# A change to a kernel

A Trainium2 kernel in raw Bass. Each change is traced through the code before it is run; then its result is given, and at the end why.

## The inputs

From the reference program:

~~~python
D_MODEL = 1024
BATCH = 1
SEQ = 128
DEPTH = 2
DEC_BATCH = 1
DEC_SEQ = 512
PAST_LEN = 128
GRID_W = 64
N_MIXERS = 2
N_MLA = (DEPTH + 1) // 2
N_CONV = DEPTH // 2
N_HEADS = 8
Q_LORA = 512
KV_LORA = 256
QK_NOPE = 128
QK_ROPE = 64
QK_DIM = QK_NOPE + QK_ROPE
V_DIM = 128
ROPE_THETA = 10000.0
CONV_WIDTH = 31
CONV_PAD = (CONV_WIDTH - 1) // 2
D_FF = ((8 * D_MODEL // 3 + 255) // 256) * 256
Q_BLOCK = 128
EPS = 1e-6
kernel_name = "hybrid_mla_conformer_diffusion_step"
_drawn_inputs = setup_inputs
def setup_inputs(seed: int = 0) -> dict:
    key = jax.random.key(seed)
    ks = iter(jax.random.split(key, 64))
    f32 = jnp.float32
    def w(shape, fan_in, mult=1.0):
        return jax.random.normal(next(ks), shape, f32) * (mult * fan_in ** -0.5)
    def gain(shape):
        return 1.0 + 0.02 * jax.random.normal(next(ks), shape, f32)
    def bias(shape):
        return 0.01 * jax.random.normal(next(ks), shape, f32)
    D = D_MODEL
    return {
        "x_prompt": jax.random.normal(next(ks), (BATCH, SEQ, D), f32),
        "x_sample": jax.random.normal(next(ks), (DEC_BATCH, DEC_SEQ, D), f32),
        "cache_ckv": jax.random.normal(next(ks), (DEC_BATCH, N_MLA, PAST_LEN, KV_LORA), f32),
        "cache_kpe": jax.random.normal(next(ks), (DEC_BATCH, N_MLA, PAST_LEN, QK_ROPE), f32),
        "c": jax.random.normal(next(ks), (DEC_BATCH, D), f32),
        "c_ctx": jax.random.normal(next(ks), (D,), f32),
        "w_mod": w((DEPTH, D, 6 * D), D, 0.5),
        "b_mod": bias((DEPTH, 6 * D)),
        "norm_mix": gain((DEPTH, D)),
        "norm_ffn": gain((DEPTH, D)),
        "mla_w_dq": w((N_MLA, D, Q_LORA), D),
        "mla_q_norm": gain((N_MLA, Q_LORA)),
        "mla_w_uq": w((N_MLA, Q_LORA, N_HEADS * QK_DIM), Q_LORA),
        "mla_w_dkv": w((N_MLA, D, KV_LORA + QK_ROPE), D),
        "mla_kv_norm": gain((N_MLA, KV_LORA)),
        "mla_w_ukv": w((N_MLA, KV_LORA, N_HEADS * (QK_NOPE + V_DIM)), KV_LORA),
        "mla_q_hnorm": gain((N_MLA, QK_DIM)),
        "mla_k_hnorm": gain((N_MLA, QK_DIM)),
        "mla_w_o": w((N_MLA, N_HEADS * V_DIM, D), N_HEADS * V_DIM),
        "conv_w_pw1": w((N_CONV, D, 2 * D), D),
        "conv_b_pw1": bias((N_CONV, 2 * D)),
        "conv_w_dw": w((N_CONV, CONV_WIDTH, D), CONV_WIDTH),
        "conv_b_dw": bias((N_CONV, D)),
        "conv_ln_g": gain((N_CONV, D)),
        "conv_ln_b": bias((N_CONV, D)),
        "conv_w_pw2": w((N_CONV, D, D), D),
        "conv_b_pw2": bias((N_CONV, D)),
        "ffn_w_gate": w((DEPTH, D, D_FF), D),
        "ffn_w_up": w((DEPTH, D, D_FF), D),
        "ffn_w_down": w((DEPTH, D_FF, D), D_FF),
    }
def setup_inputs(seed=0):
    import zlib
    import numpy as np
    out = dict(_drawn_inputs(seed))
    spreads = {}
    factors = {'cache_ckv': 6.065,
     'cache_kpe': 8.0,
     'b_mod': 4.171,
     'norm_mix': 2.968,
     'norm_ffn': 6.611,
     'mla_q_norm': 8.0,
     'mla_kv_norm': 2.949,
     'mla_q_hnorm': 8.0,
     'mla_k_hnorm': 8.0,
     'conv_b_pw1': 64.0,
     'conv_b_dw': 52.423,
     'conv_ln_g': 64.0,
     'conv_ln_b': 64.0,
     'conv_b_pw2': 64.0}
    for name, (base, spread) in spreads.items():
        noise = np.random.default_rng([zlib.crc32(name.encode()), seed]).standard_normal(out[name].shape)
        drawn = base * np.exp(spread * noise) if base else spread * noise
        out[name] = __import__('jax').numpy.asarray(drawn.astype(out[name].dtype))
    for name, factor in factors.items():
        out[name] = (out[name] * factor).astype(out[name].dtype)
    return out
~~~

## The kernel

This version passes the check below. Parts that the changes do not touch are left out, as marked.

~~~python
from contextlib import ExitStack
import numpy as np
import concourse.bass as bass
from concourse import mybir
P = 128
F32 = mybir.dt.float32
F32R = mybir.dt.float32r
I32 = mybir.dt.int32
ALU = mybir.AluOpType
ACT = mybir.ActivationFunctionType
CTX, LAT = 128, 512
TOK = CTX + LAT
PAST = 128
KEYS = CTX + PAST + LAT
D = 1024
KT = D // P
HALF = TOK // 2
HEADS, NOPE, ROPE, VD = 8, 128, 64, 128
QK = NOPE + ROPE
QL, KVL = 512, 256
QLT, KVT = QL // P, KVL // P
FF = 2816
FT = FF // P
TAPS, PAD = 31, 15
# ... lines 25 to 33 left out
QT = TOK // P
NKT = KEYS // P
# ... lines 36 to 41 left out
V1 = {"b_mod": 0, "norm_mix": 96, "norm_ffn": 112}
# ... lines 43 to 47 left out
def rope_tables():
# ... lines 49 to 53 left out
    cos = np.concatenate([np.cos(ar), np.cos(ar), np.cos(ac), np.cos(ac)], axis=1).T
    sin = np.concatenate([np.sin(ar), np.sin(ar), np.sin(ac), np.sin(ac)], axis=1).T
    rot = np.zeros((P, P), np.float32)
    q = ROPE // 4
    for b in range(0, P, ROPE // 2):
        for i in range(q):
# ... lines 60 to 68 stand in the diff
HOLD = 12
LAST_DOWN = (1, len(DOWN_K) - 1)
Y_GROUPS = ((0, 4), (4, 7), (7, 8))
# ... lines 72 to 78 stand in the diff
    o += [("qn", 0), ("rb", "ck"), ("pe", 0), "kpstat", ("kn", 0), "kprot", "ctxout", ("rot", 0), ("hstat", 0), ("v", 0), ("rk", 0)]
    for h in range(HEADS):
        o += [("s", h, t) for t in range(QT)]
        more = h + 1 < HEADS
# ... lines 83 to 92 stand in the diff
    def ffn(l):
        r = norm(f"ffn{l}")
        for step, (kind, a, _) in enumerate(ffn_steps()):
            mh = [("mh", step - 1)] if l == 0 and step else []
            if kind == "pair":
# ... lines 98 to 119 left out
def program(nc, x_prompt, x_sample, cache_ckv, cache_kpe, c, c_ctx, w_mod, b_mod, norm_mix, norm_ffn,
# ... lines 121 to 127 left out
    with ctx:
# ... lines 129 to 134 left out
        def sb(name, shape, at, dt=F32):
            return nc.alloc_sbuf_tensor_at(name, shape, dt, offset=at)
        R_X, R_HH, R_HL = region(KT * TOK * 4), region(KT * TOK * 4), region(KT * TOK * 4)
        R_HID = region(2 * HID_SLOTS * TOK * 4)
        R_RAW, R_WH, R_WL = region(2 * UNIT * 4), region(2 * UNIT * 4), region(2 * UNIT * 4)
        R_MOD = region(2 * 1024 * 4)
        R_T = [region(TOK * 4) for _ in range(8)]
        R_P, R_PE = region(4 * TOK * 4 + CTX * 4), region(2 * TOK * 4)
        X = sb("X", [P, KT, TOK], R_X)
        HH = sb("HH", [P, KT, TOK], R_HH, F32R)
        HL = sb("HL", [P, KT, TOK], R_HL, F32R)
        HIDH = sb("HIDH", [P, HID_SLOTS, TOK], R_HID, F32R)
        HIDL = sb("HIDL", [P, HID_SLOTS, TOK], R_HID + HID_SLOTS * TOK * 4, F32R)
        RAW = sb("RAW", [P, 2, UNIT], R_RAW)
        WH = sb("WH", [P, 2, UNIT], R_WH, F32R)
# ... lines 150 to 159 stand in the diff
        TMP = [sb(f"TMP{i}", [P, TOK], R_T[2 + i]) for i in range(2)]
        ACTV = [sb(f"ACTV{i}", [P, TOK], R_T[4 + i]) for i in range(2)]
        SCALED = [TMP[0], TMP[1], SQ[0]]
        LNSQ = [SQ[0], SQ[1], TMP[0], TMP[1]]
        SUM = sb("SUM", [P, TOK], R_T[6])
        RSTD = sb("RSTD", [P, TOK], R_T[7])
        XROWS = sb("XROWS", [P, QT, D], R_HID)
        CROWS = sb("CROWS", [P, KVL + P], R_P)
        TAPROWS = sb("TAPROWS", [TAPS, D], R_P + 2048)
        CQH = sb("CQH", [P, QLT, TOK], R_HID, F32R)
        CQL = sb("CQL", [P, QLT, TOK], R_HID + 10240, F32R)
        CKH = sb("CKH", [P, KVT, KEYS], R_HID + 20480, F32R)
        CKL = sb("CKL", [P, KVT, KEYS], R_HID + 26624, F32R)
# ... lines 173 to 180 left out
        KPSQ = sb("KPSQ", [P, KEYS], R_P + 5120)
        ROPET = sb("ROPET", [P, LAT], R_P + 8192)
        KPRAW = sb("KPRAW", [P, KEYS], R_PE)
        ROPEQ = sb("ROPEQ", [P, LAT], R_T[6] + KEYS * 4)
        RK = sb("RK", [P, KEYS], R_T[6])
        KSQ = sb("KSQ", [P, KEYS], R_T[0])
# ... lines 187 to 199 left out
        QSQ, PEG = TMP[1], TMP[0]
        PESQ = sb("PESQ", [P, TOK], R_MOD + 5376)
# ... lines 202 to 204 left out
        DIAGN = sb("DIAGN", [P, QT, P], R_T[4])
# ... lines 206 to 218 left out
        def small(name, shape, dt=F32):
            n = 4
            for s in shape[1:]:
                n *= s
            at = region((n + 31) // 32 * 32)
            return sb(name, shape, at, dt)
        EYE = small("EYE", [P, P])
        ROT = small("ROT", [P, P])
        ONES = small("ONES", [P, P])
# ... lines 228 to 234 stand in the diff
        GQK = small("GQK", [P, 1])
        RS = small("RS", [P, 4, 12])
        RSI = small("RSI", [P, 12], I32)
        KPSS = small("KPSS", [P, NKT])
        RQ = [small(f"RQ{i}", [P, QT]) for i in range(2)]
        LNSS = small("LNSS", [P, QT])
        HST = small("HST", [P, 12])
        MAX8 = small("MAX8", [P, QT])
        NB8 = small("NB8", [P, QT])
# ... lines 244 to 248 left out
        def sem(name):
            if name not in sems:
                sems[name] = ctx.enter_context(nc.semaphore(name))
            return sems[name]
        mm_done = sem("mm_done")
# ... lines 254 to 256 left out
        mods_landed = [sem(f"mods_landed{i}") for i in range(MOD_SLOTS)]
        moda_landed = [sem(f"moda_landed{i}") for i in range(ROW_SLOTS)]
        bgw_landed = [sem(f"bgw_landed{i}") for i in range(BG_SLOTS)]
        def tile2(name):
            s = T[name] % 4
            return PS[:, 2 * s:2 * s + 2, :]
        def free_of(name):
            return tile_read[T[name] % 4]
        def filled(eng, name):
            eng.wait_ge(mm_done, T[name] + 1)
        def was_read(eng, name):
            eng.wait_ge(free_of(name), T[name] // 4 + 1)
        def tap_done(eng, n):
            i = max(t for t in range(KT) if TAP0[t] <= n)
            j = n - TAP0[i]
            if j == PE_TAPS[i] - 1:
                filled(eng, ("cv", i))
            else:
# ... lines 275 to 284 stand in the diff
            return w[:, c0:c0 + n].rearrange("(k p) n -> p k n", p=P)
        units = []
        def full(kt, w, c0):
            return (kt * 256, [(lambda r, kt=kt: r[:, 0:kt * 256].rearrange("p (k n) -> p k n", k=kt), cols(w, c0))])
        for m in range(0, QLT, 2):
            units.append((("dq", m), *full(KT, w_dq[0], m * P)))
        units.append((("dkv", 0), *full(KT, w_dkv[0], 0)))
        dup = [(lambda r, i=i: r[:, 0:KT * P].rearrange("p (k n) -> p k n", k=KT)[:, :, i * ROPE:(i + 1) * ROPE],
                cols(w_dkv[0], KVL, ROPE)) for i in range(2)]
# ... lines 294 to 333 left out
        NORMS, DIAGS, nsum, ndiag = {}, {}, 0, 0
# ... lines 335 to 341 left out
        for n, tiles in (("mix0", KT), ("cq", QLT), ("ck", KVT), ("ffn0", KT), ("mix1", KT), ("ln", KT), ("ffn1", KT)):
# ... lines 343 to 345 left out
        n_vec, n_late = [0], [0]
        block = ctx.enter_context(nc.Block())
        @block.sync
        def _(sp):
            def vec(dst, src):
                sp.dma_start(dst, src).then_inc(sem("vec_landed"), 16)
                n_vec[0] += 16
            def late(dst, src):
                sp.dma_start(dst, src).then_inc(sem("late_landed"), 16)
                n_late[0] += 16
            rows = lambda a: a.rearrange("(r p) -> r p", p=P)
            flat = lambda a: a.rearrange("l n -> (l n)")
            sp.dma_start(EYE[:], const["eye"]).then_inc(sem("eye_landed"), 16)
# ... lines 359 to 372 left out
            late(CROWS[:, 0:KVL], cache_ckv[0, 0])
            for i in range(2):
                late(CROWS[:, KVL + i * ROPE:KVL + (i + 1) * ROPE], cache_kpe[0, 0])
            for i, (name, _, pieces) in enumerate(units):
                if name == ("head", 0):
                    filled(sp, "mods")
                    sp.dma_start(COS[:], const["cos"]).then_inc(sem("rope_landed"), 16)
                    sp.dma_start(SIN[:], const["sin"]).then_inc(sem("rope_landed"), 16)
                if name == ("wo", 0):
# ... lines 382 to 387 stand in the diff
                    was_read(sp, "ctxout")
                    sp.dma_start(new_ckv[0, 0], CKOUT[:, 0:KVL]).then_inc(sem("stored"), 16)
                    sp.dma_start(new_kpe[0, 0], CKOUT[:, KVL:]).then_inc(sem("stored"), 16)
            for a, b in Y_GROUPS:
                was_read(sp, ("y", b - 1))
                ys = slice(a * P, b * P)
                sp.dma_start(y_prompt[0][:, ys], YROWS[:, 0, ys]).then_inc(sem("y_stored"), 16)
                sp.dma_start(y_sample[0].rearrange("(t p) d -> p t d", p=P)[:, :, ys], YROWS[:, 1:QT, ys]).then_inc(sem("y_stored"), 16)
            sp.wait_ge(sem("stored"), 32)
# ... lines 397 to 407 stand in the diff
                    row_used(pool, i - ROW_SLOTS)
                j, k = divmod(i, KT)
                pool.dma_start(MODA[i % ROW_SLOTS][:], w_mod[0, k * P:(k + 1) * P, 2 * D + j * 512:2 * D + (j + 1) * 512]).then_inc(moda_landed[i % ROW_SLOTS], 16)
            filled(pool, ("o", HEADS - 1, 2))
            pool.wait_ge(sem("stored"), 32)
            def half_rows(i):
                j, k = divmod(i, KT)
                l, c0 = divmod(FIRST_BG * D + j * 512, 6 * D)
                pool.dma_start(BGW[i % BG_SLOTS][:], w_mod[l, k * P:(k + 1) * P, c0:c0 + 512]).then_inc(bgw_landed[i % BG_SLOTS], 16)
# ... lines 417 to 433 left out
            for k in range(KT // 2):
                pool.wait_ge(sem("sq_made"), SQ_BASE["ln"] + 2 * k + 2)
                a, b = LNSQ[2 * k % 4][:], LNSQ[2 * k % 4 + 1][:]
                nc.gpsimd.tensor_tensor(a, a, b, ALU.add).then_inc(sem("ln_pair"), 1)
        @block.tensor
        def _(pe):
            mm = nc.tensor.matmul
            n_unit = [0]
            def begin(name):
                n = T[name]
                if n >= 4:
                    pe.wait_ge(tile_read[n % 4], n // 4)
                return tile2(name)
# ... lines 447 to 498 left out
            def stat(n, before=0, after=0):
# ... lines 500 to 507 left out
            def spread(name, diags, first):
                ps = begin(name)
                for t, d in enumerate(diags):
                    pe.wait_ge(sem("diag_ready"), first + t + 1)
                    ins = mm(ps[:, t // 3, (t % 3) * P:(t % 3 + 1) * P], ONES[:], d, start=True, stop=True)
                ins.then_inc(mm_done, 1)
            diagn = [DIAGN[:, t, :] for t in range(QT)]
            tr = nc.tensor.transpose
            pe.wait_ge(sem("eye_landed"), 16)
            pe.wait_ge(sem("vec_landed"), n_vec[0])
            pe.wait_ge(sem("ones_set"), 1)
            ps = begin("vec")
            tr(ps[:, 0, 0:P], ROWS[:], EYE[:])
            tr(ps[:, 0, P:P + NV2], ROWS2[:], EYE[0:NV2, 0:NV2]).then_inc(mm_done, 1)
            pe.wait_ge(sem("x_landed"), 32)
            for k in range(KT):
                ps = begin(("x", k))
                for t in range(QT):
# ... lines 526 to 558 stand in the diff
                w = unit_begin(("dq", m))
                if m == 0:
                    pair([("dq", 0), ("dq", 1)], w, HH, HL, h_wait(APPLY["mix0"]))
                    continue
                for j in range(2):
# ... lines 564 to 578 left out
            def rotate_keys():
                ps = begin("kprot")
                pe.wait_ge(sem("kpg_ready"), 1)
                mm(ps[:, 0, :], ROT[:], KPSQ[:, KEYS - LAT:KEYS], start=True, stop=True).then_inc(mm_done, 1)
            def cache_rows():
# ... lines 584 to 586 left out
                tr(ps[:, 0, KVL:KVL + ROPE], KPRAW[0:ROPE, 0:CTX], EYE[0:ROPE, 0:ROPE]).then_inc(mm_done, 1)
            def queries(h):
                w = unit_begin(("head", h))
                product(("qn", h), w, 0, QLT, P, CQH, CQL).then_inc(mm_done, 1)
                if h == 0:
                    spread(("rb", "ck"), diagn, DIAGS["ck"])
                if h % 2 == 0:
                    product(("pe", h), w, 1024, QLT, P, CQH, CQL).then_inc(mm_done, 1)
            def keys(h):
                s = U[("head", h)] % 2
                product(("kn", h), (WH[:, s, :], WL[:, s, :]), 512, KVT, 256, CKH, CKL, n=KEYS // 2).then_inc(mm_done, 1)
            def rotate_queries(h):
                if h % 2 == 0:
# ... lines 600 to 637 stand in the diff
            def values(h):
                s = U[("head", h)] % 2
                ps = begin(("v", h))
                for t in range(NKT):
                    o = ps[:, t // 3, (t % 3) * P:(t % 3 + 1) * P]
                    for k in range(KVT):
# ... lines 644 to 649 left out
            def scores(h, t):
                ps = begin(("s", h, t))
                lo, hi = (0, ROPE) if h % 2 == 0 else (ROPE, P)
# ... lines 653 to 660 left out
            def turn(h, t):
                ps = begin(("pt", h, t))
                pe.wait_ge(sem("prob_ready"), QT * h + t + 1)
                if t == 0:
                    tr(ps[:, 0, 0:P], PROBC[:], EYE[:]).then_inc(mm_done, 1)
# ... lines 666 to 688 left out
            pe.wait_ge(sem("ck_ready"), KVT)
# ... lines 690 to 696 left out
            for h in range(HEADS):
# ... lines 698 to 700 left out
                for t in range(QT):
                    scores(h, t)
                more = h + 1 < HEADS
                if more:
                    queries(h + 1)
# ... lines 706 to 714 stand in the diff
                if h < N_ROWS:
                    turn_rows(h)
                if more:
                    values(h + 1)
                    key_spread(h + 1)
# ... lines 720 to 828 left out
        def _(act):
# ... lines 830 to 832 left out
            def round_units(upto):
                while n_hi[0] <= min(upto, len(units) - 1):
                    u = n_hi[0]
                    act.wait_ge(raw_landed[u % 2], landed[u])
                    if u >= 2:
                        filled(act, unit_last[u - 2])
                    n = units[u][1]
                    A(WH[:, u % 2, 0:n], RAW[:, u % 2, 0:n], ACT.Copy).then_inc(hi_done, 1)
                    n_hi[0] += 1
            def square(norm, m, src, tiles=KT):
# ... lines 843 to 847 left out
                A(dst, src, ACT.Square).then_inc(sem("sq_made"), 1)
            def spread_copy(name, dst, n):
# ... lines 850 to 852 left out
                A(dst[:, 3 * P:n * P], ps[:, 1, 0:(n - 3) * P], ACT.Copy).then_inc(free_of(name), 1)
            def apply(norm, l, half):
                for k in range(KT):
                    act.wait_ge(sem("t_ready"), KT * APPLY[norm] + k + 1)
                    for a, b, s in SEGS:
                        ins = A(HH[:, k, a:b], SCALED[k % 3][:, a:b], ACT.Identity,
                                bias=MODV[:, l, s, 24 * half + k:24 * half + k + 1])
                    ins.then_inc(sem("part_hi"), 1)
# ... lines 861 to 880 stand in the diff
                    round_units(U[("dq", m)] + 1)
                filled(act, ("dq", m))
                square("cq", m, tile2(("dq", m))[:, :, 0:HALF], QLT)
                A(row2(CQRAW[:, m, :]), tile2(("dq", m))[:, :, 0:HALF], ACT.Copy).then_inc(free_of(("dq", m)), 1)
            round_units(U[("dkv", 0)] + 1)
            for m in range(KVT):
                filled(act, ("dkv", m))
                square("ck", m, tile2(("dkv", m))[:, :, 0:HALF], KVT)
                A(row2(CKRAW[:, m, :]), tile2(("dkv", m))[:, :, 0:HALF], ACT.Copy).then_inc(free_of(("dkv", m)), 1)
            spread_copy(("rb", "cq"), RSTD, QT)
            round_units(U[("dkv", 2)] + 1)
            for m in range(QLT):
                act.wait_ge(sem("cq_t"), m + 1)
                A(CQH[:, m, :], TMP[m % 2][:], ACT.Copy).then_inc(sem("cq_hi"), 1)
            n = ("dkv", KVT)
            filled(act, n)
            for bank, a, b, t, s in PSEGS:
                to = t if s == 0 else t + PAST
# ... lines 899 to 905 stand in the diff
                n = ("qn", h)
                filled(act, n)
                if h == 0:
                    filled(act, ("rb", "ck"))
                A(row2(QNH[:]), tile2(n)[:, :, 0:HALF], ACT.Copy, scale=GQK[:, 0:1])
                A(row2(QSQ[:]), tile2(n)[:, :, 0:HALF], ACT.Square).then_inc(sem("qn_hi"), 1)
                if h % 2 == 0:
                    n = ("pe", h)
                    filled(act, n)
                    A(row2(PESQ[:]), tile2(n)[:, :, 0:HALF], ACT.Square).then_inc(sem("pe_sq"), 1)
            def keys(h):
# ... lines 917 to 920 left out
                A(k2(KNH[:]), tile2(n)[:, :, 0:KEYS // 2], ACT.Copy).then_inc(sem("kn_hi"), 1)
                if h % 2 == 0:
                    act.wait_ge(sem("q_rotated"), h // 2 + 1)
                    A(QPH[:], PEG[:], ACT.Copy).then_inc(sem("qp_hi"), 1)
            def values(h):
                n = ("v", h)
                filled(act, n)
                A(VH[:].rearrange("p (b j) v -> p b (j v)", b=2), tile2(n)[:, :, 0:3 * P], ACT.Copy).then_inc(sem("v_hi"), 1)
            def round_output(k):
                was_read(act, ("o", k, 2))
                A(OH[:, k, :], O[:, k, :], ACT.Copy).then_inc(sem("o_hi"), 1)
            queries(0)
            spread_copy(("rb", "ck"), RSTD, QT)
            for m in range(KVT):
                act.wait_ge(sem("ck_t"), m + 1)
                A(CKH[:, m, 0:CTX], CKRAW[:, m, 0:CTX], ACT.Copy)
                A(CKH[:, m, CTX + PAST:KEYS], CKRAW[:, m, CTX:TOK], ACT.Copy).then_inc(sem("ck_hi"), 1)
            act.wait_ge(sem("kp_rotated"), 1)
            A(KPH[:], KPSQ[:], ACT.Copy).then_inc(sem("kp_hi"), 1)
            keys(0)
            filled(act, "ctxout")
            A(CKOUT[:], tile2("ctxout")[:, 0, 0:KVL + ROPE], ACT.Copy).then_inc(free_of("ctxout"), 1)
            values(0)
            spread_copy(("rk", 0), RK, NKT)
            for h in range(HEADS):
# ... lines 946 to 952 left out
                for t in range(QT):
                    n = ("pt", h, t)
                    filled(act, n)
                    if t == 0:
                        A(PTCH[:], tile2(n)[:, 0, 0:P], ACT.Copy).then_inc(sem("pt_hi"), 1)
                    else:
                        g, c0 = (t - 1) // 2, (t - 1) % 2 * P
                        for bank, k0, k1 in ((0, 0, 3), (1, 3, 5)):
                            ins = A(PTH[:, g, k0:k1, c0:c0 + P],
                                    tile2(n)[:, bank, 0:(k1 - k0) * P].rearrange("p (k q) -> p k q", q=P), ACT.Copy)
                        ins.then_inc(sem("pt_hi"), 1)
                if h + 1 < HEADS:
                    keys(h + 1)
                else:
                    round_units(U[("wo", 0)])
                    for k in range(HEADS - 1):
# ... lines 969 to 975 stand in the diff
                    a, b = ((0, CTX), (CTX, CTX + 256), (CTX + 256, TOK))[g]
                    A(O[:, h, a:b], tile2(n)[:, 0, 0:b - a], ACT.Copy).then_inc(free_of(n), 1)
                if h + 1 < HEADS:
                    values(h + 1)
                    spread_copy(("rk", h + 1), RK, NKT)
# ... lines 981 to 987 left out
            def half_scale(l, steps):
                for i in range(n_bg[0], n_bg[0] + steps * (l == 0)):
                    act.wait_ge(sem("bgw_first"), i + 1)
                    w = BGW[i % BG_SLOTS][:]
                    A(w, w, ACT.Copy, scale=SC[:, i % KT, 1:2]).then_inc(sem("bgw_scaled"), 1)
                n_bg[0] += steps * (l == 0)
            def ffn(l):
# ... lines 995 to 997 left out
                for kind, a, f0 in ffn_steps():
                    if kind == "pair":
                        round_units(U[("gate", l, a)] + 1)
                        half_scale(l, 2)
                        for j in range(2):
# ... lines 1003 to 1006 left out
                            A(row2(ACTV[j][:]), tile2(n)[:, :, 0:HALF], ACT.Silu).then_inc(free_of(n), 1)
                        round_units(U[("up", l, a)] + 1)
                        half_scale(l, 2)
                        for j in range(2):
                            was_read(act, ("up", l, a + j))
                            A(HIDH[:, (a + j) % HID_SLOTS, :], TMP[j][:], ACT.Copy).then_inc(sem("hid_hi"), 1)
# ... lines 1013 to 1023 left out
            def output_copy(k):
# ... lines 1025 to 1028 left out
                ins.then_inc(free_of(n), 1)
            ffn(0)
            A(WTH[:], WTAP[:], ACT.Copy).then_inc(sem("wth_ready"), 1)
            spread_copy(("rb", "mix1"), RSTD, QT)
            apply("mix1", 1, 0)
            def tap_diagonals(i):
                for j in range(PE_TAPS[i]):
# ... lines 1036 to 1039 left out
                    A(TDL[:, n % DIAG_SLOTS, :], EYE[:], ACT.Copy, scale=WTL[:, i, j:j + 1]).then_inc(sem("tap_lo"), 1)
            def gated(i):
                was_read(act, ("a", i))
                A(GPH[i % 2][:], GP[i % 2][:], ACT.Copy).then_inc(sem("gp_hi"), 1)
# ... lines 1044 to 1046 left out
            for i in range(KT):
# ... lines 1048 to 1051 left out
                c0 = V2["b_pw1"] + KT + i
                A(row2(ACTV[i % 2][:]), tile2(n)[:, :, 0:HALF], ACT.Sigmoid, bias=VT2[:, c0:c0 + 1]).then_inc(free_of(n), 1)
# ... lines 1054 to 1064 left out
            for k in range(KT):
# ... lines 1066 to 1068 left out
                c0 = V2["ln_b"] + k
                A(ACTV[k % 2][:], SCALED[k % 3][:], ACT.Silu, bias=VT2[:, c0:c0 + 1]).then_inc(sem("swish"), 1)
                act.wait_ge(sem("swish"), k + 1)
                A(HH[:, k, :], ACTV[k % 2][:], ACT.Copy).then_inc(sem("part_hi"), 1)
# ... lines 1073 to 1080 left out
        def _(dve):
# ... lines 1082 to 1087 left out
            def split_units(upto):
                while n_lo[0] <= min(upto, len(units) - 1):
                    u = n_lo[0]
                    dve.wait_ge(hi_done, u + 1)
                    n = units[u][1]
                    V.tensor_tensor(WL[:, u % 2, 0:n], RAW[:, u % 2, 0:n], WH[:, u % 2, 0:n].bitcast(F32),
                                    ALU.subtract).then_inc(lo_done, 1)
                    n_lo[0] += 1
            def add_sum(m, a, b):
                if n_add[0] and m > 1:
                    dve.wait_ge(sem("sq_added"), n_add[0])
                V.tensor_tensor(SUM[:], a if m == 1 else SUM[:], b, ALU.add).then_inc(sem("sq_added"), 1)
# ... lines 1100 to 1105 left out
            def rsqrt(n):
                link(V.tensor_scalar(RSI[:, 0:n], RS[:, 0, 0:n].bitcast(I32), 1, None, ALU.arith_shift_right))
                link(V.tensor_scalar(RS[:, 1, 0:n].bitcast(I32), RSI[:, 0:n], -1.0, 1597463007.0, ALU.mult, ALU.add))
                for _ in range(3):
# ... lines 1110 to 1112 left out
                    link(V.scalar_tensor_tensor(out=RS[:, 1, 0:n], in0=RS[:, 3, 0:n], scalar=1.5, in1=RS[:, 1, 0:n],
                                                op0=ALU.add, op1=ALU.mult))
            def norm(n, dim):
                filled(dve, ("stat", n))
                s = ("stat", n)
                V.tensor_scalar(RS[:, 0, 0:QT], tile2(s)[:, 0, 0:QT], 1.0 / dim, EPS, ALU.mult, ALU.add).then_inc(free_of(s), 1)
                was_read(dve, s)
                inverse_root()
            def inverse_root():
# ... lines 1122 to 1139 stand in the diff
                                                     in1=VT1[:, g0:g0 + KT], op0=ALU.add, op1=ALU.mult)
                    link(ins)
            def half_steps(l, steps):
                for i in range(n_bg[0], n_bg[0] + steps * (l == 0)):
                    j, k = divmod(i, KT)
# ... lines 1145 to 1158 left out
            def apply(norm_name, l, half):
# ... lines 1160 to 1169 left out
                for k in range(KT):
# ... lines 1171 to 1175 left out
                    for a, b, s in SEGS:
                        ins = V.scalar_tensor_tensor(out=HL[:, k, a:b], in0=SCALED[k % 3][:, a:b],
                                                     scalar=MODV[:, l, s, 24 * half + k:24 * half + k + 1],
                                                     in1=HH[:, k, a:b].bitcast(F32), op0=ALU.add, op1=ALU.subtract)
                    ins.then_inc(sem("h_ready"), 1)
            def residual(n, m, l, which):
                filled(dve, n)
                for bank, a, b, t, s in PSEGS:
                    g = MODV[:, l, s, 8 * which + m:8 * which + m + 1]
# ... lines 1185 to 1191 stand in the diff
            V.tensor_copy(VT2[:], ps[:, 0, P:P + NV2]).then_inc(free_of("vec"), 1)
            for k in range(KT):
                n = ("x", k)
                filled(dve, n)
                V.tensor_copy(X[:, k, 0:3 * P], tile2(n)[:, 0, 0:3 * P])
                V.tensor_copy(X[:, k, 3 * P:TOK], tile2(n)[:, 1, 0:2 * P]).then_inc(free_of(n), 1)
                if k >= 1:
                    add_square("mix0", k - 1)
            add_square("mix0", KT - 1)
# ... lines 1201 to 1217 stand in the diff
                    split_units(U[("dq", m)] + 1)
                add_square("cq", m, QLT)
            split_units(U[("dkv", 0)] + 1)
            for m in range(KVT):
                if m == 1:
                    filled(dve, ("stat", "cq"))
# ... lines 1224 to 1243 left out
            def queries(h):
# ... lines 1245 to 1247 left out
                V.scalar_tensor_tensor(out=row2(QNL[:]), in0=tile2(n)[:, :, 0:HALF], scalar=GQK[:, 0:1],
                                       in1=row2(QNH[:]).bitcast(F32), op0=ALU.mult, op1=ALU.subtract).then_inc(free_of(n), 1)
                if h % 2 == 0:
                    n = ("pe", h)
                    dve.wait_ge(sem("pe_sq"), h // 2 + 1)
                    V.tensor_scalar(row2(PEG[:]), tile2(n)[:, :, 0:HALF], VT2[:, V2["gq_pe"]:V2["gq_pe"] + 1], None,
                                    ALU.mult).then_inc(free_of(n), 1)
            def keys(h):
                n = ("kn", h)
                dve.wait_ge(sem("kn_hi"), h + 1)
                k2 = lambda r: r.rearrange("p (b t) -> p b t", b=2)
                V.tensor_tensor(k2(KNL[:]), tile2(n)[:, :, 0:KEYS // 2], k2(KNH[:]).bitcast(F32),
                                ALU.subtract).then_inc(free_of(n), 1)
                if h % 2 == 0:
                    n = ("rot", h)
                    filled(dve, n)
                    V.tensor_tensor(ROPEQ[:], tile2(n)[:, 0, :], SIN[:], ALU.mult).then_inc(free_of(n), 1)
# ... lines 1265 to 1267 left out
                    V.tensor_tensor(PEG[:, CTX:TOK], PEG[:, CTX:TOK], ROPEQ[:], ALU.add).then_inc(sem("q_rotated"), 1)
# ... lines 1269 to 1273 left out
            def head_norm(h):
# ... lines 1275 to 1277 left out
                V.tensor_tensor(HST[:, QT:QT + NKT], tile2(n)[:, 0, QT:QT + NKT], KPSS[:], ALU.add).then_inc(free_of(n), 1)
# ... lines 1279 to 1282 left out
                for t in range(NKT):
                    V.tensor_scalar(DIAGK[t][:], EYE[:], RS[:, 1, QT + t:QT + t + 1], None, ALU.mult).then_inc(sem("diag_ready"), 1)
            def values(h):
# ... lines 1286 to 1288 left out
                V.tensor_tensor(v2(VL[:]), tile2(n)[:, :, 0:3 * P], v2(VH[:]).bitcast(F32), ALU.subtract).then_inc(free_of(n), 1)
# ... lines 1290 to 1305 left out
            V.tensor_copy(KPSS[:], tile2("kpstat")[:, 0, 0:NKT]).then_inc(free_of("kpstat"), 1)
            was_read(dve, "kpstat")
            V.tensor_scalar(KPSQ[:], KPRAW[:], VT2[:, V2["gk_pe"]:V2["gk_pe"] + 1], None, ALU.mult).then_inc(sem("kpg_ready"), 1)
# ... lines 1309 to 1311 left out
            V.tensor_tensor(ROPET[:], tile2("kprot")[:, 0, :], SIN[:], ALU.mult).then_inc(free_of("kprot"), 1)
            was_read(dve, "kprot")
            late = KPSQ[:, KEYS - LAT:KEYS]
            link(V.tensor_tensor(late, late, COS[:], ALU.mult))
            V.tensor_tensor(late, late, ROPET[:], ALU.add).then_inc(sem("kp_rotated"), 1)
# ... lines 1317 to 1323 left out
            for h in range(HEADS):
                was_read(dve, ("rk", h))
                def peak(t):
# ... lines 1327 to 1332 left out
                    V.tensor_tensor_reduce(out=o, in0=i0, in1=i1, scale=1.0, scalar=-3.0e38, op0=ALU.mult, op1=ALU.max,
                                           accum_out=MAX8[:, t:t + 1]).then_inc(free_of(n), 1)
# ... lines 1335 to 1349 left out
                for t in range(QT):
                    n = ("pt", h, t)
                    dve.wait_ge(sem("pt_hi"), QT * h + t + 1)
                    if t == 0:
                        V.tensor_tensor(PTCL[:], tile2(n)[:, 0, 0:P], PTCH[:].bitcast(F32), ALU.subtract).then_inc(free_of(n), 1)
                    else:
                        g, c0 = (t - 1) // 2, (t - 1) % 2 * P
# ... lines 1357 to 1360 left out
                        ins.then_inc(free_of(n), 1)
# ... lines 1362 to 1389 left out
            def ffn(l):
# ... lines 1391 to 1393 left out
                for step, (kind, a, f0) in enumerate(ffn_steps()):
                    if kind == "pair":
# ... lines 1396 to 1401 left out
                        for j in range(2):
# ... lines 1403 to 1405 left out
                            V.tensor_tensor(row2(TMP[j][:]), tile2(n)[:, :, 0:HALF], row2(ACTV[j][:]), ALU.mult).then_inc(free_of(n), 1)
# ... lines 1407 to 1418 left out
            V.tensor_tensor(WTL[:], WTAP[:], WTH[:].bitcast(F32), ALU.subtract).then_inc(sem("taps_split"), 1)
# ... lines 1420 to 1422 left out
            def gated(i):
# ... lines 1424 to 1433 left out
                ins.then_inc(free_of(n), 1)
# ... lines 1435 to 1443 left out
            def taps(i, first, end):
# ... lines 1445 to 1449 left out
            def joined(i):
# ... lines 1451 to 1455 left out
                ins.then_inc(free_of(n), 1)
# ... lines 1457 to 1474 left out
            for i in range(KT):
                V.scalar_tensor_tensor(out=row2(Y[:, i, :]), in0=tile2("mu")[:, :, 0:HALF], scalar=-1.0 / D,
                                       in1=row2(Y[:, i, :]), op0=ALU.mult, op1=ALU.add).then_inc(sem("y_centred"), 1)
            V.tensor_copy(MAX8[:, 0:1], tile2("mu")[:, 0, 0:1]).then_inc(free_of("mu"), 1)
            filled(dve, ("stat", "ln"))
            V.tensor_reduce(out=LNSS[:], in_=tile2(("stat", "ln"))[:, 0, 0:QT * KT // 2].rearrange("p (t k) -> p t k", k=KT // 2),
                            op=ALU.add, axis=mybir.AxisListType.X).then_inc(free_of(("stat", "ln")), 1)
# ... lines 1482 to 1523 left out
~~~

## The check

Each version is built for the chip and then run in the instruction-level simulator with its race detector on. The run must end, and the outputs must be finite and agree with the reference within bounds. A version can fail by a data race, a semaphore race, a deadlock, NaN or inf, wrong values, a read of memory that it has not written, or a refusal by the build. The simulator fills memory that was never written with NaN and refuses most reads of bytes that still belong to an earlier tile. The race detector takes semaphore waits and drains, with what follows from them, as order. Queue order serves between TensorE's matmuls and transposes, except in the row-tile case below; on another engine it does not order a compute instruction's write after an earlier compute instruction's read, whatever the distance. It also counts as data races, when nothing orders them, two engines on one PSUM bank and 32-partition quadrant, reads included; two matmuls from different row tiles of one tiling mode into one bank and quadrant; and two Pool instructions in which different Q7 cores both read or both write the same 16 partitions, the cores being counted from each operand's start partition. A wait on an engine's compute instruction covers its earlier compute instructions. Most reads of SBUF or PSUM bytes last written under another tensor's name are refused, padding included.

## Change 1, to the kernel above

~~~diff
--- before.py
+++ after.py
@@ -60,9 +60,11 @@
             rot[b + q + i, b + i] = -1.0
             rot[b + i, b + q + i] = 1.0
     return (np.concatenate([cos, cos]).astype(np.float32), np.concatenate([sin, sin]).astype(np.float32), rot)
+COLG = 32
+GROUPS = P // COLG
 N_ROWS = 6
 ROW_SLOTS = 4
-MOD_SLOTS = 7
+MOD_SLOTS = KT
 FIRST_BG = 5
 N_HALF = 2 * (12 - FIRST_BG)
 BG_SLOTS = 6
@@ -72,7 +74,7 @@
 def tile_order():
     o = ["vec"] + [("x", k) for k in range(KT)]
     norm = lambda n: [("stat", n), ("rb", n)]
-    o += [("stat", "mix0"), ("mrow", 0), ("mrow", 1), ("rb", "mix0"), "taps", "cache", "mods"]
+    o += ["mrow", ("stat", "mix0"), ("rb", "mix0"), "late", "mods"]
     o += [("dq", m) for m in range(QLT)]
     o += [("dkv", 0), ("stat", "cq"), ("dkv", 1), ("rb", "cq"), ("dkv", 2), ("stat", "ck")]
     even = lambda h, n: [(n, h)] if h % 2 == 0 else []
@@ -83,10 +85,10 @@
         if more:
             o += [("qn", h + 1), *even(h + 1, "pe")]
         o += [("pt", h, t) for t in range(QT)]
+        ma, mb = ([("ma", h)], [("mb", h)]) if h < N_ROWS else ([], [])
         if more:
-            o += [("kn", h + 1), *even(h + 1, "rot"), ("hstat", h + 1)]
-        ma, mb = ([("ma", h)], [("mb", h)]) if h < N_ROWS else ([], [])
-        o += ma + [("o", h, g) for g in range(3)] + mb
+            o += [*even(h + 1, "rot"), *ma, ("kn", h + 1), ("hstat", h + 1)]
+        o += [("o", h, g) for g in range(3)] + mb
         if more:
             o += [("v", h + 1), ("rk", h + 1)]
     o += [("wo", m) for m in range(KT)]
@@ -150,10 +152,11 @@
         WL = sb("WL", [P, 2, UNIT], R_WL, F32R)
         MODS_A = sb("MODS_A", [P, 5, 2 * D], R_HH)
         MODS_B = sb("MODS_B", [P, 2, 2 * D], R_HID + 32768)
-        MODS = [MODS_A[:, i] for i in range(5)] + [MODS_B[:, i] for i in range(2)]
-        MROW = sb("MROW", [2, 2 * D], R_MOD)
+        MODS_C = sb("MODS_C", [P, 2 * D], R_T[2])
+        MODS = [MODS_A[:, i] for i in range(5)] + [MODS_B[:, i] for i in range(2)] + [MODS_C[:]]
+        MROW = sb("MROW", [P, 512], R_MOD)
         MODA = [sb(f"MODA{i}", [P, 512], (R_WH, R_WL)[i // 2] + (i % 2 * UNIT + 1536) * 4) for i in range(ROW_SLOTS)]
-        MROWA = sb("MROWA", [2, 512], R_HH + 7 * TOK * 4)
+        MROWA = sb("MROWA", [P, 512], R_HH + 7 * TOK * 4)
         BGW = [sb(f"BGW{i}", [P, 512], R_MOD + 2048 * i if i < 4 else R_P + 8192 + 2048 * (i - 4)) for i in range(BG_SLOTS)]
         BGACC = [sb(f"BGACC{i}", [P, 2, 512], R_P + 4096 * i) for i in range(2)]
         SQ = [sb(f"SQ{i}", [P, TOK], R_T[i]) for i in range(2)]
@@ -228,7 +231,8 @@
         VT1 = small("VT1", [P, P])
         VT2 = small("VT2", [P, NV2])
         WTAP = small("WTAP", [P, KT, TAPS])
-        SC = small("SC", [P, KT, 2])
+        SC = small("SC", [P, KT, COLG])
+        PICK = small("PICK", [P, 2])
         MODV = small("MODV", [P, 2, 2, 48])
         GAIN = small("GAIN", [P, 2, 2, 2, KT])
         GB = small("GB", [P, 2, KT])
@@ -275,10 +279,10 @@
                 eng.wait_ge(sem("tap_used"), TAP0[i] - i + j + 1)
         def row_used(eng, i):
             j, k = divmod(i, KT)
-            if k == KT - 1:
+            if k >= GROUPS:
                 filled(eng, ("ma", j))
             else:
-                eng.wait_ge(sem("rows_used"), (KT - 1) * j + k + 1)
+                eng.wait_ge(sem("rows_used"), j + 1)
         def row2(ap):
             return ap.rearrange("p (b t) -> p b t", b=2)
         def cols(w, c0, n=256):
@@ -382,6 +386,8 @@
                     filled(sp, ("rk", HEADS - 1))
                 if i >= 2:
                     sp.wait_ge(lo_done, i - 1)
+                else:
+                    sp.wait_ge(mods_landed[(3, KT - 1)[i]], 16)
                 for view, src in pieces:
                     sp.dma_start(view(RAW[:, i % 2, :]), src).then_inc(raw_landed[i % 2], 16)
                 if name == ("head", 2):
@@ -397,11 +403,8 @@
             sp.wait_ge(sem("y_stored"), 32 * len(Y_GROUPS))
         @block.gpsimd
         def _(pool):
-            pool.wait_ge(sem("vec_landed"), n_vec[0])
             for k in range(KT):
-                if k >= MOD_SLOTS:
-                    pool.wait_ge(sem("mods_used"), k - MOD_SLOTS + 1)
-                pool.dma_start(MODS[k % MOD_SLOTS], w_mod[0, k * P:(k + 1) * P, 0:2 * D]).then_inc(mods_landed[k % MOD_SLOTS], 16)
+                pool.dma_start(MODS[k], w_mod[0, k * P:(k + 1) * P, 0:2 * D]).then_inc(mods_landed[k], 16)
             filled(pool, ("dkv", 1))
             for i in range(N_ROWS * KT):
                 if i >= ROW_SLOTS:
@@ -526,33 +529,30 @@
                     ins = tr(ps[:, t // 3, (t % 3) * P:(t % 3 + 1) * P], XROWS[:, t, k * P:(k + 1) * P], EYE[:])
                 ins.then_inc(mm_done, 1)
             pe.wait_ge(sem("sc_ready"), 2)
-            rows = [begin(("mrow", i)) for i in range(2)]
+            def late_rows():
+                pe.wait_ge(sem("late_landed"), n_late[0])
+                ps = begin("late")
+                for k in range(KT):
+                    tr(ps[:, 0, k * TAPS:(k + 1) * TAPS], TAPROWS[:, k * P:(k + 1) * P], EYE[0:TAPS, 0:TAPS])
+                for j in range(KVT + 1):
+                    ins = tr(ps[:, 1, j * P:(j + 1) * P], CROWS[:, j * P:(j + 1) * P], EYE[:])
+                ins.then_inc(mm_done, 1)
+            rows = begin("mrow")
             for k in range(KT):
                 if k == KT // 2:
                     stat("mix0")
-                pe.wait_ge(mods_landed[k % MOD_SLOTS], 16 * (k // MOD_SLOTS + 1))
+                if k == KT - 2:
+                    spread(("rb", "mix0"), diagn, DIAGS["mix0"])
+                    late_rows()
+                pe.wait_ge(mods_landed[k], 16)
                 for i in range(4):
-                    ins = mm(rows[i // 2][0:2, i % 2, :], SC[:, k, :], MODS[k % MOD_SLOTS][:, i * 512:(i + 1) * 512],
+                    ins = mm(rows[COLG * i:COLG * (i + 1), 0, :], SC[:, k, :], MODS[k][:, i * 512:(i + 1) * 512],
                              start=(k == 0), stop=(k == KT - 1))
-                    if k == KT - 1 and i % 2:
-                        ins.then_inc(mm_done, 1)
-                if k < KT - 1:
-                    ins.then_inc(sem("mods_used"), 1)
-            spread(("rb", "mix0"), diagn, DIAGS["mix0"])
-            pe.wait_ge(sem("late_landed"), n_late[0])
-            ps = begin("taps")
-            for k in range(KT):
-                ins = tr(ps[:, 0, k * TAPS:(k + 1) * TAPS], TAPROWS[:, k * P:(k + 1) * P], EYE[0:TAPS, 0:TAPS])
-            ins.then_inc(mm_done, 1)
-            ps = begin("cache")
-            for j in range(KVT + 1):
-                ins = tr(ps[:, 0, j * P:(j + 1) * P], CROWS[:, j * P:(j + 1) * P], EYE[:])
             ins.then_inc(mm_done, 1)
             ps = begin("mods")
-            for i in range(2 * KT):
-                if i % KT == 0:
-                    was_read(pe, ("mrow", i // KT))
-                ins = tr(ps[:, 0, 2 * i:2 * i + 2], MROW[:, i * P:(i + 1) * P], EYE[0:2, 0:2])
+            was_read(pe, "mrow")
+            for i in range(4):
+                ins = tr(ps[:, 0, i * P:(i + 1) * P], MROW[:, i * P:(i + 1) * P], EYE[:])
             ins.then_inc(mm_done, 1)
             h_wait = lambda n: (lambda k: pe.wait_ge(sem("h_ready"), KT * n + k + 1))
             for m in range(0, QLT, 2):
@@ -600,38 +600,32 @@
                     ps = begin(("rot", h))
                     was_read(pe, ("pe", h))
                     mm(ps[:, 0, :], ROT[:], PEG[:, CTX:TOK], start=True, stop=True).then_inc(mm_done, 1)
-            def head_stat(h, half=None):
+            def head_stat(h):
                 lo, hi = (0, ROPE) if h % 2 == 0 else (ROPE, P)
                 ps = begin(("hstat", h))
                 pe.wait_ge(sem("qn_hi"), h + 1)
                 pe.wait_ge(sem("pe_sq"), h // 2 + 1)
-                if half is not None:
-                    rows = begin(("ma", half))
-                for k in range(KT):
-                    if half is not None and k < KT - 1:
-                        modulate(rows, half, k)
-                    for t in ((0,), (1,), (2,), (3, 4), (5, 6), (7, 8), (9, 10), ())[k]:
-                        o = ps[:, 0, t:t + 1]
-                        if t < QT:
-                            mm(o, QSQ[:, t * P:(t + 1) * P], ONES[:, 0:1], start=True, stop=False)
-                            mm(o, PESQ[lo:hi, t * P:(t + 1) * P], ONES[lo:hi, 0:1], start=False, stop=True)
-                        else:
-                            if t == QT:
-                                pe.wait_ge(sem("kn_hi"), h + 1)
-                            ins = mm(o, KSQ[:, (t - QT) * P:(t - QT + 1) * P], ONES[:, 0:1], start=True, stop=True)
+                for t in range(QT):
+                    o = ps[:, 0, t:t + 1]
+                    mm(o, QSQ[:, t * P:(t + 1) * P], ONES[:, 0:1], start=True, stop=False)
+                    mm(o, PESQ[lo:hi, t * P:(t + 1) * P], ONES[lo:hi, 0:1], start=False, stop=True)
+                pe.wait_ge(sem("kn_hi"), h + 1)
+                for t in range(NKT):
+                    ins = mm(ps[:, 0, QT + t:QT + t + 1], KSQ[:, t * P:(t + 1) * P], ONES[:, 0:1], start=True, stop=True)
                 ins.then_inc(mm_done, 1)
-                if half is not None:
-                    modulate(rows, half, KT - 1)
-            def modulate(ps, j, k):
-                i = KT * j + k
-                pe.wait_ge(moda_landed[i % ROW_SLOTS], 16 * (i // ROW_SLOTS + 1))
-                ins = mm(ps[0:2, 0, :], SC[:, k, :], MODA[i % ROW_SLOTS][:], start=(k == 0), stop=(k == KT - 1))
-                ins.then_inc(sem("rows_used") if k < KT - 1 else mm_done, 1)
+            def modulate(ps, j, step):
+                for g in range(GROUPS):
+                    i = KT * j + GROUPS * step + g
+                    pe.wait_ge(moda_landed[i % ROW_SLOTS], 16 * (i // ROW_SLOTS + 1))
+                    ins = mm(ps[COLG * g:COLG * (g + 1), 0, :], SC[:, GROUPS * step + g, :], MODA[i % ROW_SLOTS][:],
+                             start=(step == 0), stop=(step == 1))
+                ins.then_inc(mm_done if step else sem("rows_used"), 1)
             def turn_rows(j):
                 ps = begin(("mb", j))
+                pe.wait_ge(sem("pick_made"), 1)
                 was_read(pe, ("ma", j))
                 for i in range(4):
-                    ins = tr(ps[:, 0, 2 * i:2 * i + 2], MROWA[:, i * P:(i + 1) * P], EYE[0:2, 0:2])
+                    ins = mm(ps[:, 0, 2 * i:2 * i + 2], MROWA[:, i * P:(i + 1) * P], PICK[:], start=True, stop=True)
                 ins.then_inc(mm_done, 1)
             def key_spread(h):
                 spread(("rk", h), [d[:] for d in DIAGK], DIAGS[("rk", h)])
@@ -706,9 +700,14 @@
                 for t in range(QT):
                     turn(h, t)
                 if more:
+                    rotate_queries(h + 1)
+                    if h < N_ROWS:
+                        rows = begin(("ma", h))
+                        modulate(rows, h, 0)
                     keys(h + 1)
-                    rotate_queries(h + 1)
-                    head_stat(h + 1, h if h < N_ROWS else None)
+                    head_stat(h + 1)
+                    if h < N_ROWS:
+                        modulate(rows, h, 1)
                 was_read(pe, ("v", h))
                 for g in range(3):
                     weighted(h, g)
@@ -861,20 +860,19 @@
             act.dma_start(XROWS[:, 0, :], x_prompt[0]).then_inc(sem("x_landed"), 16)
             act.dma_start(XROWS[:, 1:QT, :], x_sample[0].rearrange("(t p) d -> p t d", p=P)).then_inc(sem("x_landed"), 16)
             was_read(act, "vec")
+            act.wait_ge(sem("sc_zero"), 1)
             A(SC[:, :, 0], VT2[:, V2["c_ctx"]:V2["c_ctx"] + KT], ACT.Silu).then_inc(sem("sc_ready"), 1)
             A(SC[:, :, 1], VT2[:, V2["c"]:V2["c"] + KT], ACT.Silu).then_inc(sem("sc_ready"), 1)
             for k in range(KT):
                 was_read(act, ("x", k))
                 square("mix0", k, X[:, k, :])
-            round_units(1)
-            for i in range(2):
-                filled(act, ("mrow", i))
-                A(MROW[:, i * D:(i + 1) * D].rearrange("p (b n) -> p b n", b=2), tile2(("mrow", i))[0:2, :, :],
-                  ACT.Copy).then_inc(free_of(("mrow", i)), 1)
             spread_copy(("rb", "mix0"), RSTD, QT)
-            filled(act, "cache")
-            ps = tile2("cache")
-            A(CKH[:, :, CTX:CTX + PAST], ps[:, 0, 0:KVL].rearrange("p (j t) -> p j t", j=KVT), ACT.Copy).then_inc(sem("cache_hi"), 1)
+            filled(act, "late")
+            ps = tile2("late")
+            A(CKH[:, :, CTX:CTX + PAST], ps[:, 1, 0:KVL].rearrange("p (j t) -> p j t", j=KVT), ACT.Copy).then_inc(sem("cache_hi"), 1)
+            round_units(0)
+            filled(act, "mrow")
+            A(MROW[:], tile2("mrow")[:, 0, :], ACT.Copy).then_inc(free_of("mrow"), 1)
             apply("mix0", 0, 0)
             for m in range(QLT):
                 if m % 2 == 0:
@@ -899,7 +897,7 @@
                 ins = A(KPRAW[:, to:to + b - a], tile2(n)[:, bank, a:b], ACT.Copy)
             ins.then_inc(free_of(n), 1)
             was_read(act, n)
-            was_read(act, "cache")
+            was_read(act, "late")
             A(KPSQ[:], KPRAW[:], ACT.Square).then_inc(sem("kpsq_ready"), 1)
             def queries(h):
                 round_units(U[("head", min(h + 1, HEADS - 1))])
@@ -969,7 +967,7 @@
                         round_output(k)
                 if h < N_ROWS:
                     filled(act, ("ma", h))
-                    A(MROWA[:], tile2(("ma", h))[0:2, 0, :], ACT.Copy).then_inc(free_of(("ma", h)), 1)
+                    A(MROWA[:], tile2(("ma", h))[:, 0, :], ACT.Copy).then_inc(free_of(("ma", h)), 1)
                 for g in range(3):
                     n = ("o", h, g)
                     filled(act, n)
@@ -1122,18 +1120,26 @@
                 rsqrt(QT)
                 for t in range(QT):
                     V.tensor_scalar(DIAGN[:, t, :], EYE[:], RS[:, 1, t:t + 1], None, ALU.mult).then_inc(sem("diag_ready"), 1)
-            def mod_read_chunk(n, ch, t0, tiles, c0=0, give=True):
+            def first_chunk(ch):
+                src = tile2("mods")[:, 0, :].rearrange("p (i g c) -> p g i c", i=4, g=GROUPS)[:, 2 * ch:2 * ch + 2]
+                b = VT1[:, V1["b_mod"] + 8 * ch:V1["b_mod"] + 8 * ch + KT].rearrange("p (g i) -> p g i", g=2)
+                for s in range(2):
+                    ins = V.tensor_tensor(MODV[:, 0, s, 8 * ch:8 * ch + KT].rearrange("p (g i) -> p g i", g=2), src[:, :, :, s], b, ALU.add)
+                return ins
+            def mod_read_chunk(n, ch, t0, tiles):
                 l, j = divmod(ch, 6)
                 filled(dve, n)
-                src = tile2(n)[:, 0, c0:c0 + 2 * tiles].rearrange("p (k s) -> p k s", s=2)
+                src = tile2(n)[:, 0, 0:2 * tiles].rearrange("p (k s) -> p k s", s=2)
                 at = 8 * j + t0
                 b = VT1[:, V1["b_mod"] + 48 * l + at:V1["b_mod"] + 48 * l + at + tiles]
                 for s in range(2):
                     ins = V.tensor_tensor(MODV[:, l, s, at:at + tiles], src[:, :, s], b, ALU.add)
-                if give:
-                    ins.then_inc(free_of(n), 1)
-                if j in (1, 4) and t0 + tiles == KT:
+                ins.then_inc(free_of(n), 1)
+                if t0 + tiles == KT:
                     was_read(dve, n)
+                    mod_gains(l, j)
+            def mod_gains(l, j):
+                if j in (1, 4):
                     g0 = V1["norm_mix" if j == 1 else "norm_ffn"] + KT * l
                     for s in range(2):
                         ins = V.scalar_tensor_tensor(out=GAIN[:, l, j // 4, s, :], in0=MODV[:, l, s, 8 * j:8 * j + 8], scalar=1.0,
@@ -1185,7 +1191,11 @@
                     ins = V.scalar_tensor_tensor(out=X[:, m, t:t + b - a], in0=tile2(n)[:, bank, a:b], scalar=g,
                                                  in1=X[:, m, t:t + b - a], op0=ALU.mult, op1=ALU.add)
                 ins.then_inc(free_of(n), 1)
+            V.memset(SC[:], 0.0).then_inc(sem("sc_zero"), 1)
             V.memset(ONES[:], 1.0).then_inc(sem("ones_set"), 1)
+            dve.wait_ge(sem("eye_landed"), 16)
+            V.tensor_reduce(out=PICK[:], in_=EYE[:].rearrange("p (g c) -> p c g", g=GROUPS)[:, 0:2, :],
+                            op=ALU.add, axis=mybir.AxisListType.X).then_inc(sem("pick_made"), 1)
             filled(dve, "vec")
             ps = tile2("vec")
             V.tensor_copy(VT1[:], ps[:, 0, 0:P])
@@ -1201,17 +1211,19 @@
             was_read(dve, "vec")
             link(V.tensor_tensor(GQK[:], VT2[:, V2["gq"]:V2["gq"] + 1], VT2[:, V2["gk"]:V2["gk"] + 1], ALU.mult))
             norm("mix0", D)
-            split_units(1)
-            filled(dve, "taps")
-            V.tensor_copy(WTAP[:].rearrange("p k t -> p (k t)"), tile2("taps")[:, 0, 0:KT * TAPS]).then_inc(free_of("taps"), 1)
-            filled(dve, "cache")
+            filled(dve, "late")
+            V.tensor_copy(WTAP[:].rearrange("p k t -> p (k t)"), tile2("late")[:, 0, 0:KT * TAPS])
             dve.wait_ge(sem("cache_hi"), 1)
-            ps = tile2("cache")
-            V.tensor_tensor(CKL[:, :, CTX:CTX + PAST], ps[:, 0, 0:KVL].rearrange("p (j t) -> p j t", j=KVT),
+            ps = tile2("late")
+            V.tensor_tensor(CKL[:, :, CTX:CTX + PAST], ps[:, 1, 0:KVL].rearrange("p (j t) -> p j t", j=KVT),
                             CKH[:, :, CTX:CTX + PAST].bitcast(F32), ALU.subtract)
-            V.tensor_copy(KPRAW[:, CTX:CTX + PAST], ps[:, 0, KVL:KVL + P]).then_inc(free_of("cache"), 1)
-            for ch in range(2):
-                mod_read_chunk("mods", ch, 0, KT, 16 * ch, ch == 1)
+            V.tensor_copy(KPRAW[:, CTX:CTX + PAST], ps[:, 1, KVL:KVL + P]).then_inc(free_of("late"), 1)
+            split_units(0)
+            filled(dve, "mods")
+            first_chunk(0)
+            first_chunk(1).then_inc(free_of("mods"), 1)
+            was_read(dve, "mods")
+            mod_gains(0, 1)
             apply("mix0", 0, 0)
             for m in range(QLT):
                 if m % 2 == 0:
~~~

### Trace

1. The diff, in order.
   - Constants: COLG = 32, GROUPS = 4, MOD_SLOTS 7 to 8.
   - tile_order: "mrow" replaces two tiles, "late" replaces "taps" and "cache", and ma/rot/kn are reordered.
   - SBUF: new MODS_C at R_T[2]; MROW and MROWA become [P, 512]; SC becomes [P, KT, 32]; new PICK.
   - row_used: `rows_used` now counts once per j.
   - SP: units 0 and 1 wait on mods_landed[3] and [7].
   - Pool: the `vec_landed` and `mods_used` waits go; eight DMAs are issued at once.
   - PE: row products by column group, spread and late_rows at k = 6, 128-wide transposes, split modulate, PICK products.
   - ACT: sc_zero wait, one MROW copy, "late" copies, full MROWA copy.
   - DVE: first_chunk, mod_gains, SC memset, PICK reduction, "late" reads.

2. Tile slots. vec is 0, x is 1 to 8, mrow 9, stat 10, rb 11, late 12, mods 13. PE begins them in the order mrow, stat (k = 4), rb and late (k = 6), mods, which matches. mods shares slot 1 with mrow, and `begin("mods")` needs tile_read[1] >= 3, meaning x1, x5 and mrow read. ACT frees mrow after its MROW copy, which waits for filled mrow. The later list puts rot, ma, kn, hstat before o; PE does rotate_queries, begin ma, keys, head_stat, the same order. No cycle appears.

3. PSUM rows. `rows[COLG*i:COLG*(i+1), 0, :]` is 32 partitions at 0, 32, 64, 96 of one bank, 512 fp32 wide, so exactly 2 KiB. SC[:, k, :] gives M = 32. Do four open groups in one bank clear each other? The Trainium skill's PSUM page puts the clearing at bank × quadrant, and each group owns one quadrant. They differ by column tile, all with K = 128, so no second row tile enters. In modulate, step 0 starts each quadrant and step 1 adds to it. That closes.

4. Row values. SC is memset to 0 by DVE, sc_zero is waited by ACT before both Silu writes, and PE waits sc_ready >= 2. Every column of the 32 is therefore written. MROW then has 128 written partitions. Transpose i puts row group g, column s at ps[:, 128i + 32g + s]. first_chunk views it as (i g c), takes g = 2ch and 2ch+1, and writes tile 4g' + i. For ch = 1, g = 2, i = 0 this is mod column 1024, tile 8, as needed.

5. PICK. EYE seen as (g c), c = 0..1, summed over g, is 1 where p % 32 == c. It is read after eye_landed. The product of MROWA with PICK adds the four partial rows, k = 0..3 plus 4..7. Output is ps[:, 2i:2i+2], the old layout. pick_made is waited on PE. Correct.

6. Row slots. i = 8j + k. For k < 4 the slot is released by rows_used >= j + 1, incremented at step 0; for k >= 4 by filled ma j. Pool's i = 4 waits rows_used >= 1, and PE's step 1 needs i = 4..7, issued after step 0. This holds, also at j = 5.

7. "late". Taps fill bank 0 with 8·31 = 248 columns; cache rows fill bank 1 with 384. DVE reads bank 0 then bank 1 after cache_hi, which ACT posts after its own bank 1 read. The last DVE instruction frees the tile; ACT's read is covered by that cache_hi wait.

8. Pool's first loop: `pool.dma_start(MODS[k], w_mod[...]).then_inc(mods_landed[k], 16)` for k = 0..7, with no wait before any. MODS[0..4] fill 40960 bytes from R_HH, which is HH plus HL. MODS[5..6] start 32768 bytes into R_HID, beyond XROWS (20480). MODS[7] is `MODS_C = sb("MODS_C", [P, 2 * D], R_T[2])`: 2048·4 = 8192 bytes per partition.

9. What lies there? Each R_T region is TOK·4 = 2560 bytes. region's body is left out, but RK at R_T[6] takes KEYS·4 = 3072 bytes and ROPEQ starts at R_T[6] + 3072 and ends at 5120, so the kernel relies on consecutive regions. From R_T[2], 8192 bytes cover R_T[2] (0 to 2560), R_T[3] (to 5120), R_T[4] (to 7680) and 512 bytes of R_T[5]. Thus TMP0, TMP1, ACTV0 and the start of ACTV1 are covered, and also `DIAGN = sb("DIAGN", [P, QT, P], R_T[4])`, 5·128·4 = 2560 bytes, all of R_T[4].

10. Is DIAGN in use while MODS_C is live? On DVE, `norm("mix0", D)` waits for filled ("stat", "mix0"), then inverse_root runs rsqrt and `V.tensor_scalar(DIAGN[:, t, :], EYE[:], ...)` for t = 0..4. PE issues stat mix0 at k = 4, having waited mods_landed[0] to [3] only. DVE's other earlier waits are on eye, vec, the x tiles, squares and its own links in the printed lines; none is mods_landed[7]. So the MODS[7] DMA write and the DIAGN writes overlap in R_T[4] with nothing between them.

11. Could an indirect order exist? PE waits mods_landed[7] only at k = 7. The spread that consumes DIAGN is at k = 6, before that wait. SP's wait on mods_landed[7] gates RAW's second unit; stat mix0 and norm do not depend on it. The order is absent in both directions.

12. What each schedule gives. If the DMA lands first, DIAGN overwrites 2560 bytes of w_mod rows, and at k = 7 the matmul reads MODS_C bytes last written as DIAGN. If it lands later, it can replace DIAGN under the spread. Either follows from the same unordered pair, and the write pair comes before the k = 7 read.

13. The next users of the span, TMP0, TMP1 in apply("mix0"), follow filled mods through DVE, hence after k = 7, and are ordered.

14. The column groups, PICK and slot counts hold. The fault expected first is the unordered DMA write of MODS_C against DVE's DIAGN writes, present on every schedule. The refused read of MODS_C under another name comes later, as second candidate.

Verdict before the run: it fails with a data race (chance of passing: 4 in 100).

### Result

The version deadlocked.

~~~text
DeadlockException: Deadlock detected!
simulate(): machine quiescent with 49 timeline(s) still parked — deadlock:
  core 0 I-1094: parked on SemWait { wait: SyncWait { sync_type: semaphore, id: 142, ant_name: Some("diag_ready"), wait_mode: sem_ge_imm, wait_value: Some(1), wait_reg: None }, receive_overhead_ns: 29 }
  core 0 I-13115: parked on SemWait { wait: SyncWait { sync_type: semaphore, id: 100, ant_name: Some("mm_done"), wait_mode: sem_ge_imm, wait_value: Some(12), wait_reg: None }, receive_overhead_ns: 8 }
[cut]
~~~

## Trying a fix

PE is parked on diag_ready >= 1 in the spread at k = 6, and the second line's mm_done >= 12 is the wait for ("rb", "mix0"), tile 11. `filled` compares one running count with T + 1, so tile_order must follow completion. The change lists "mrow" (9) before ("stat", "mix0") (10), yet mrow is posted only after k = 7. After stat mm_done is 10, while DVE's norm wants 11, so DIAGN is never made. ("ma", h) repeats the slip: it is listed before kn and hstat but finishes after both. The repair has to restore completion order; moving list entries leaves PE's overlap alone. Steps 8 to 10 also show MODS_C unordered with DIAGN, so it needs other bytes: WL's second slot holds 8192 bytes and is first written after mrow.

~~~diff
--- before.py
+++ after.py
@@ -75,5 +75,5 @@
     o = ["vec"] + [("x", k) for k in range(KT)]
     norm = lambda n: [("stat", n), ("rb", n)]
-    o += ["mrow", ("stat", "mix0"), ("rb", "mix0"), "late", "mods"]
+    o += [("stat", "mix0"), ("rb", "mix0"), "late", "mrow", "mods"]
     o += [("dq", m) for m in range(QLT)]
     o += [("dkv", 0), ("stat", "cq"), ("dkv", 1), ("rb", "cq"), ("dkv", 2), ("stat", "ck")]
@@ -88,5 +88,5 @@
         ma, mb = ([("ma", h)], [("mb", h)]) if h < N_ROWS else ([], [])
         if more:
-            o += [*even(h + 1, "rot"), *ma, ("kn", h + 1), ("hstat", h + 1)]
+            o += [*even(h + 1, "rot"), ("kn", h + 1), ("hstat", h + 1), *ma]
         o += [("o", h, g) for g in range(3)] + mb
         if more:
@@ -153,5 +153,5 @@
         MODS_A = sb("MODS_A", [P, 5, 2 * D], R_HH)
         MODS_B = sb("MODS_B", [P, 2, 2 * D], R_HID + 32768)
-        MODS_C = sb("MODS_C", [P, 2 * D], R_T[2])
+        MODS_C = sb("MODS_C", [P, 2 * D], R_WL + UNIT * 4)
         MODS = [MODS_A[:, i] for i in range(5)] + [MODS_B[:, i] for i in range(2)] + [MODS_C[:]]
         MROW = sb("MROW", [P, 512], R_MOD)
~~~

The counts become stat 10, rb 11, late 12, mrow 13, mods 14, each reached in PE's order, and ma closes after hstat. mrow moves to slot 0, whose earlier tiles vec, x3 and x7 are read first. ma's slot last held pt 3 or pt 4, read without it. WL's second slot is written by DVE only after unit 1 is rounded, behind filled mrow. The main risk is a left-out tensor, such as ROWS, sharing those bytes early. Chance of passing: 73 in 100.

The patched version passed the check.

The run confirms that both deadlock waits are met; it was not a run on a chip. The patch cures the fault and keeps the order of PE's instructions, though `begin(("ma", h))` now waits for the read of pt 3 or pt 4, where the change had it wait for pt 1 or pt 2. The ma move and the WL placement were never tested alone. That WL's second slot "holds 8192 bytes" rests on the left-out UNIT, though `full(KT)` needs 2048 words. Pool's MODA3 lies there too, behind `filled(pool, ("dkv", 1))`. Where ROWS lies is in left-out lines, so that it keeps clear of these bytes rests on the run.

## Why change 1 failed

The rule, from the code's `eng.wait_ge(mm_done, T[name] + 1)`, is that tiles must increment `mm_done` in `tile_order` order. Before the change the list ran stat, both mrow tiles, rb, and hstat before ma, as PE posted them.

A chip would hang too: these are real semaphore waits, and the Trainium skill's "Debugging Trainium Hangs" names unsatisfiable waits as a cause.

The trace in hindsight. Step 2 failed. It compared the order of `begin` calls with the list and ended "No cycle appears". `begin` only takes the slot; the numbering counts `ins.then_inc(mm_done, 1)`. The same comparison passed ma before kn. Step 6's "This holds" and step 14's claim that the slot counts hold are false for the same reason: with ma numbered before kn, `filled` for ma j is already met by kn's increment, before `modulate` step 1 has read rows 4 to 7, so it does not protect those slots. Step 2 also misnamed tiles: slot 1 holds x0, x4 and mrow, not x1 and x5.

Step 10 quoted the stat wait without its value, so it took DIAGN as reached. Neither schedule of step 12 occurs in this version, and the verdict of a data race is wrong for the same reason. Step 14's "present on every schedule" is false: DVE never writes DIAGN here.

The overlap in steps 8 to 11 is sound as layout, given consecutive regions, but no run showed the race. The patched version lacks it, since MODS_C lies in WL's second slot. Apart from Pool's load of MODS_C itself, DVE and Pool write there only after waits that follow the mrow products.

To carry over. When a change interleaves tiles that share one counting semaphore, list the increments in the order the engine issues them and compare each with the number its waiters expect; the order of the `begin` calls does not settle it.
